# Scan layout rework: block-diagonal inverse table, chunk-major XR layout, wider scan matmuls, and the planner's fp32 matmul cost

A Trainium2 kernel in Tile, reviewed for correctness before it was run.

## The reference

~~~python
import math
import jax, jax.numpy as jnp
from jax import lax
import numpy as np
D_MODEL = 2048
BATCH = 1
SEQ = 512
DEPTH = 1
N_META = 16
CONV_W = D_MODEL // 2
N_CONV_GROUPS = 16
CONV_K = 3
RWKV_W = D_MODEL // 2
HEAD_N = 64
N_RWKV_HEADS = RWKV_W // HEAD_N
DECAY_LORA = 96
AAA_LORA = 96
GATE_LORA = 256
D_FF = 5632
FFN_K = 3
RMS_EPS = 1e-6
GN_EPS = 64e-5
DECAY_SCALE = math.exp(-0.5)
CONV_COLS = 3 * CONV_W
RWKV_COLS = 3 * RWKV_W + DECAY_LORA + AAA_LORA + GATE_LORA
IN_COLS = CONV_COLS + RWKV_COLS
kernel_name = "hymba_conv_rwkv7_hybrid_layer"
def rmsnorm(x, g):
    xf = x.astype(jnp.float32)
    y = xf * lax.rsqrt(jnp.mean(xf * xf, axis=-1, keepdims=True) + RMS_EPS)
    return (y * g.astype(jnp.float32)).astype(x.dtype)
def causal_dwconv(x, w):
    k = w.shape[0]
    seq_len = x.shape[1]
    xp = jnp.pad(x, ((0, 0), (k - 1, 0), (0, 0)))
    y = xp[:, 0:seq_len] * w[0]
    for i in range(1, k):
        y = y + xp[:, i:i + seq_len] * w[i]
    return y
def token_shift(z, mu):
    z_prev = jnp.pad(z, ((0, 0), (1, 0), (0, 0)))[:, :-1]
    return z + (z_prev - z) * mu
def rwkv7_scan(r, w, k, v, a_vec, b_vec):
    bsz, _, h, n = r.shape
    xs = tuple(jnp.swapaxes(t, 0, 1) for t in (r, w, k, v, a_vec, b_vec))
    def step(s, inp):
        r_t, w_t, k_t, v_t, a_t, b_t = inp
        sa = jnp.einsum('bhvk,bhk->bhv', s, a_t)
        s = s * w_t[:, :, None, :] + sa[..., None] * b_t[:, :, None, :] + v_t[..., None] * k_t[:, :, None, :]
        y_t = jnp.einsum('bhvk,bhk->bhv', s, r_t)
        return s, y_t
    s0 = jnp.zeros((bsz, h, n, n), jnp.float32)
    _, ys = lax.scan(step, s0, xs)
    return jnp.swapaxes(ys, 0, 1)
def short_conv_group(zc, conv_w):
    gate_b, gate_c, hx = jnp.split(zc, 3, axis=-1)
    return gate_b * causal_dwconv(gate_c * hx, conv_w)
def rwkv7_group(zr, mu_rwkv, w_decay_up, w0, a_up, a0, g_up, k_k, k_a, r_k, ln_x_w, ln_x_b):
    bsz, seq_len, _ = zr.shape
    zr = token_shift(zr, mu_rwkv)
    o1 = RWKV_W; o2 = 2 * RWKV_W; o3 = 3 * RWKV_W
    o4 = o3 + DECAY_LORA; o5 = o4 + AAA_LORA
    r = zr[..., :o1]
    k = zr[..., o1:o2]
    v = zr[..., o2:o3]
    wd = zr[..., o3:o4]
    ad = zr[..., o4:o5]
    gd = zr[..., o5:]
    f32 = jnp.float32
    log_w = -DECAY_SCALE * jax.nn.sigmoid((w0 + jnp.tanh(wd) @ w_decay_up).astype(f32))
    a = jax.nn.sigmoid(a0 + ad @ a_up)
    g = jax.nn.sigmoid(gd) @ g_up
    hs = (bsz, seq_len, N_RWKV_HEADS, HEAD_N)
    kk = (k * k_k).astype(f32).reshape(hs)
    kk = kk / jnp.maximum(jnp.sqrt(jnp.sum(kk * kk, axis=-1, keepdims=True)), 1e-12)
    k = k * (1.0 + (a - 1.0) * k_a)
    r_h = r.astype(f32).reshape(hs)
    k_h = k.astype(f32).reshape(hs)
    v_h = v.astype(f32).reshape(hs)
    a_h = a.astype(f32).reshape(hs)
    y = rwkv7_scan(r_h, jnp.exp(log_w).reshape(hs), k_h, v_h, -kk, kk * a_h)
    mean = jnp.mean(y, axis=-1, keepdims=True)
    var = jnp.mean(jnp.square(y - mean), axis=-1, keepdims=True)
    y = (y - mean) * lax.rsqrt(var + GN_EPS)
    y = y.reshape(bsz, seq_len, RWKV_W) * ln_x_w.astype(f32) + ln_x_b.astype(f32)
    bonus = jnp.sum(r_h * k_h * r_k.astype(f32), axis=-1, keepdims=True) * v_h
    y = y + bonus.reshape(bsz, seq_len, RWKV_W)
    return (y * g.astype(f32)).astype(zr.dtype)
def conv_glu(x, w_gate_up, conv_ffn, w_down):
    gu = x @ w_gate_up
    gate, up = jnp.split(gu, 2, axis=-1)
    gate = causal_dwconv(gate, conv_ffn)
    return (jax.nn.silu(gate) * up) @ w_down
def setup_inputs(seed: int = 0) -> dict:
    key = jax.random.key(seed)
    ks = jax.random.split(key, 24)
    f32 = jnp.float32
    nrm = lambda k, shape, s: jax.random.normal(k, shape, f32) * s
    d = D_MODEL
    return {
        "x": nrm(ks[0], (BATCH, SEQ, d), 1.0),
        "meta_tokens": nrm(ks[1], (N_META, d), 1.0),
        "g_pre_mix": 1.0 + nrm(ks[2], (d,), 0.05),
        "w_in": nrm(ks[3], (d, IN_COLS), d ** -0.5),
        "conv_w": nrm(ks[4], (CONV_K, CONV_W), CONV_K ** -0.5),
        "mu_rwkv": jax.random.uniform(ks[5], (RWKV_COLS,), f32, 0.1, 0.9),
        "w_decay_up": nrm(ks[6], (DECAY_LORA, RWKV_W), 0.1 * DECAY_LORA ** -0.5),
        "w0": nrm(ks[7], (RWKV_W,), 0.5) - 0.5,
        "a_up": nrm(ks[8], (AAA_LORA, RWKV_W), 0.1 * AAA_LORA ** -0.5),
        "a0": nrm(ks[9], (RWKV_W,), 0.1),
        "g_up": nrm(ks[10], (GATE_LORA, RWKV_W), GATE_LORA ** -0.5),
        "k_k": 0.85 + nrm(ks[11], (RWKV_W,), 0.05),
        "k_a": 1.0 + nrm(ks[12], (RWKV_W,), 0.05),
        "r_k": nrm(ks[13], (N_RWKV_HEADS, HEAD_N), 0.1),
        "ln_x_w": 1.0 + nrm(ks[14], (RWKV_W,), 0.05),
        "ln_x_b": nrm(ks[15], (RWKV_W,), 0.02),
        "w_out": nrm(ks[16], (CONV_W + RWKV_W, d), (CONV_W + RWKV_W) ** -0.5),
        "g_post_mix": 1.0 + nrm(ks[17], (d,), 0.05),
        "g_pre_ffn": 1.0 + nrm(ks[18], (d,), 0.05),
        "w_gate_up": nrm(ks[19], (d, 2 * D_FF), d ** -0.5),
        "conv_ffn": nrm(ks[20], (FFN_K, D_FF), FFN_K ** -0.5),
        "w_down": nrm(ks[21], (D_FF, d), D_FF ** -0.5),
        "g_post_ffn": 1.0 + nrm(ks[22], (d,), 0.05),
    }
def reference(x, meta_tokens, g_pre_mix, w_in, conv_w, mu_rwkv, w_decay_up, w0, a_up, a0,
              g_up, k_k, k_a, r_k, ln_x_w, ln_x_b, w_out, g_post_mix, g_pre_ffn,
              w_gate_up, conv_ffn, w_down, g_post_ffn):
    bsz = x.shape[0]
    meta = jnp.broadcast_to(meta_tokens.astype(x.dtype)[None], (bsz, N_META, x.shape[-1]))
    h = jnp.concatenate([meta, x], axis=1)
    for _ in range(DEPTH):
        n = rmsnorm(h, g_pre_mix)
        z = n @ w_in
        y_conv = short_conv_group(z[..., :CONV_COLS], conv_w)
        y_rwkv = rwkv7_group(z[..., CONV_COLS:], mu_rwkv, w_decay_up, w0, a_up, a0, g_up,
                             k_k, k_a, r_k, ln_x_w, ln_x_b)
        mix = jnp.concatenate([y_conv, y_rwkv], axis=-1) @ w_out
        h = h + rmsnorm(mix, g_post_mix)
        f = conv_glu(rmsnorm(h, g_pre_ffn), w_gate_up, conv_ffn, w_down)
        h = h + rmsnorm(f, g_post_ffn)
    return h[:, N_META:]
_drawn_inputs = setup_inputs
def setup_inputs(seed=0):
    import zlib
    import numpy as np
    out = dict(_drawn_inputs(seed))
    spreads = {}
    factors = {'w_decay_up': 8.0,
     'a_up': 3.415,
     'a0': 2.672,
     'k_k': 8.0,
     'ln_x_w': 3.116,
     'ln_x_b': 7.673}
    for name, (base, spread) in spreads.items():
        noise = np.random.default_rng([zlib.crc32(name.encode()), seed]).standard_normal(out[name].shape)
        drawn = base * np.exp(spread * noise) if base else spread * noise
        out[name] = __import__('jax').numpy.asarray(drawn.astype(out[name].dtype))
    for name, factor in factors.items():
        out[name] = (out[name] * factor).astype(out[name].dtype)
    return out
~~~

## The kernel before

This version passed the check below.

Parts that the change does not touch are left out, as marked.

~~~python
import heapq
import math
from contextlib import ExitStack, contextmanager
import numpy as np
import concourse.bass as bass
import concourse.tile as tile
from concourse import mybir
F32 = mybir.dt.float32
F32R = mybir.dt.float32r
AF = mybir.ActivationFunctionType
ALU = mybir.AluOpType
AX = mybir.AxisListType
PSUM = bass.MemoryType.PSUM
DRAM = bass.MemoryType.DRAM
D = 2048
SEQ = 512
META = 16
L = SEQ + META
KT = D // 128
CW = 1024
NP = 8
C = 32
NC = 17
LP = NC * C
T0 = META - 2
TY = L - T0
FF = 5632
NF = FF // 128
GF = 4
NG = NF // GF
EPS = 1e-6
GN_EPS = 64e-5
DS = math.exp(-0.5)
COLS = {}
NCOL = 0
# ... lines 36 to 40 left out
T_WD, T_AD, T_GD, T_K, T_R, T_V, T_CC, T_CH, T_CB = 0, 1, 2, 4, 12, 20, 28, 36, 44
NT_IN = 52
KORD = (0, 1, 2, 3, 4, 5, 6, 8, 9, 10, 11, 12, 13, 14, 15, 7)
HW = 258
HA = 264
D1, D2, D3, F3 = 1.4, 1.5, 2.75, 0.85
NS, NSE, NDE, ND, SD = 3.0, 3.42, 8.0, 8.15, 13.0
# ... lines 48 to 50 left out
LAG, LATE = 7, 6
PARTS = 3
# ... lines 53 to 55 left out
GSUMS = ((0, 4, 8), (0, 2, 4, 8, 10))
HOP = {"PE": 0.6, "DVE": 0.4, "ACT": 0.4, "POOL": 0.4, "SP": 3.0}
FILL = 9
TRIES = 8
LAND, GAP = 1.2, {"PE": 0.3, "DVE": 0, "ACT": 0, "POOL": 0, "SP": 0}
RANK = dict.fromkeys(("scan", "load", "inv", "ahead", "last", "prep", "lora", "norm", "lorain", "rkv", "conv"), 2)
class Tile:
    def __init__(self, pool, shape, dtype, kw):
        self.pool, self.shape, self.dtype, self.kw = pool, shape, dtype, kw
        self.key = (pool, kw.get("tag", kw.get("name")))
# ... lines 66 to 74 left out
    def get(self):
        if self.real is None:
            self.real = self.pool.real.tile(self.shape, self.dtype, **self.kw)
        return self.real
class View:
# ... lines 80 to 82 left out
    def shape(self):
        return (self.parts,) + self.ids.shape[1:]
    def then(self, name, args, kw, parts, ids):
        return View(self.tile, self.ops + ((name, args, kw),), parts, ids)
    def __getitem__(self, key):
# ... lines 88 to 96 left out
    def rearrange(self, pattern, **kw):
# ... lines 98 to 127 left out
        return self.then("rearrange", (pattern,), kw, self.parts, ids)
    def unsqueeze(self, d):
        return self.then("unsqueeze", (d,), {}, self.parts, np.expand_dims(self.ids, d))
    def to_broadcast(self, shape):
        return self.then("to_broadcast", (shape,), {}, self.parts, self.ids)
    def bitcast(self, dtype):
        return self.then("bitcast", (dtype,), {}, self.parts, self.ids)
    def get(self):
        x = self.tile.get()
        for name, args, kw in self.ops:
            x = getattr(x, name)(*args, **kw)
        return x
    def mask(self):
        if self.tile.pool.space == "psum":
            return 1
        m = np.zeros(self.tile.size, bool)
        m[self.ids.reshape(-1)] = True
        return int.from_bytes(np.packbits(m).tobytes(), "big")
class Pool:
    def __init__(self, plan, real, bufs, space="sbuf"):
        self.plan, self.real, self.bufs, self.space = plan, real, bufs, space
    def tile(self, shape, dtype, **kw):
        if not self.plan.on:
            return self.real.tile(shape, dtype, **kw)
        t = Tile(self, shape, dtype, kw)
        return View(t, (), shape[0], t.ids)
class Engine:
    def __init__(self, plan, name, real):
        self.plan, self.name, self.real = plan, name, real
    def __getattr__(self, op):
        def call(*args, **kw):
            if self.plan.on:
                return self.plan.keep(self, op, args, kw)
            real = [x.get() if isinstance(x, View) else x for x in args]
            return getattr(self.real, op)(*real, **{k: x.get() if isinstance(x, View) else x for k, x in kw.items()})
        return call
class Plan:
# ... lines 165 to 167 left out
    def step(self, rank, pe=None):
        old = self.rank, self.pe_rank
        self.stage += 1
        self.rank, self.pe_rank = rank, rank if pe is None else pe
        yield
        self.rank, self.pe_rank = old
    def keep(self, engine, op, args, kw):
        x = dict(i=len(self.kept), engine=engine, op=op, args=args, kw=kw, stage=self.stage, deps=set(),
                 rank=self.pe_rank if engine.name == "PE" else self.rank)
        outs = [kw["out"]] if "out" in kw else [args[0]]
        ins = [a for a in list(args[0 if "out" in kw else 1:]) + [v for k, v in kw.items() if k != "out"]
               if isinstance(a, View)]
        x["out"], x["ins"] = outs[0], ins
        for a, write in [(a, False) for a in ins] + [(a, True) for a in outs]:
            if isinstance(a, View):
                m = a.mask()
# ... lines 184 to 188 left out
    def slots(self):
        rings, seen = {}, {}
        for x in self.kept:
            for a in [x["out"]] + x["ins"]:
                if isinstance(a, View) and a.tile not in seen and a.tile.pool.space != "dram":
                    seen[a.tile] = True
                    ring = rings.setdefault(a.tile.key, [])
                    if len(ring) < a.tile.bufs:
# ... lines 197 to 206 left out
    def time(self, x):
# ... lines 208 to 212 left out
        if e == "PE":
            if self.mode(x) != (128, 128):
                return 0.055
            return n / 600 + 0.02 if x["args"][1].tile.dtype is F32 else n / 2400 + 0.0115
        if e == "SP":
            return 0.42
        if e == "POOL":
# ... lines 220 to 238 left out
    def mode(self, x):
        w = x["args"][1]
        return tuple(next(i for i in (32, 64, 128) if i >= n) for n in (w.parts, int(np.prod(w.shape[1:]))))
    def two(self, x):
# ... lines 243 to 247 left out
    def land(self, x, issued):
        a = x["out"] if isinstance(x["out"], View) and x["out"].tile.pool.space != "dram" else x["ins"][0]
        n = a.parts * 4
        for s in a.ids.shape[1:]:
            n *= s
        self.pipe = max(self.pipe, issued) + n / 230e3
        return self.pipe + LAND + (2.0 if a.parts == 4 * NC else 0)
    TABLE = {AF.Exp: 1, AF.Sigmoid: 2, AF.Tanh: 2, AF.Abs_reciprocal_sqrt: 3}
    def order(self):
        self.slots()
        units, of, last = [], {}, None
        for x in self.kept:
            pe = x["engine"].name == "PE"
            if pe and last and last[-1]["out"].tile is x["out"].tile and last[-1]["stage"] == x["stage"]:
                last.append(x)
                of[x["i"]] = of[last[0]["i"]]
# ... lines 264 to 278 left out
        for _ in range(TRIES):
            began, ends = self.run(list(zip(self.kind, first)))
            span = max(ends)
            if best is None or span < best[0]:
                best = span, began
            first = self.back(ends)
# ... lines 285 to 306 left out
    def back(self, ends):
# ... lines 308 to 313 left out
        for _ in at:
            t, e = min((free[e] if go[e] else max(free[e], wait[e][0][0]), i, e) for i, e in enumerate(HOP)
                       if go[e] or wait[e])[::2]
            while wait[e] and wait[e][0][0] <= t:
# ... lines 318 to 328 left out
    def run(self, rank):
# ... lines 330 to 338 left out
        for _ in units:
            t, e = min((free[e] if go[e] else max(free[e], wait[e][0][0]), i, e) for i, e in enumerate(HOP)
                       if go[e] or wait[e])[::2]
            while wait[e] and wait[e][0][0] <= t:
# ... lines 343 to 384 left out
def hymba(tc, I, out, ysp=None):
    nc = tc.nc
    plan = Plan(tc)
    V, S, G, PE, SP = (Engine(plan, n, e) for n, e in (("DVE", nc.vector), ("ACT", nc.scalar), ("POOL", nc.gpsimd),
                                                       ("PE", nc.tensor), ("SP", nc.sync)))
    ctx = ExitStack()
    def pool(ctx, name, bufs, kind="sbuf"):
        kw = {} if kind == "sbuf" else {"space": PSUM if kind == "psum" else DRAM}
        return Pool(plan, ctx.enter_context(tc.tile_pool(name=name, bufs=bufs, **kw)), bufs, kind)
# ... lines 394 to 396 left out
    par = cp.tile([128, NCOL], F32, name="par")
    SP.dma_start(par[:, :KT], I["par"][:, :KT])
    ones = cp.tile([128, 128], F32, name="ones")
    z0 = cp.tile([128, 1], F32, name="z0")
    V.memset(z0, 0.0)
    S.activation(out=z0, in_=z0, func=AF.Copy, scale=1.0)
    omu = cp.tile([128, 28 + NP], F32, name="omu")
    def pc(n, i):
        return par[:, COLS[n] + i:COLS[n] + i + 1]
    if ysp is None:
        ysp = dp.tile([KT, 128, TY], F32, name="ysp")
    def wload(src, into=None):
        raw = wp.tile([128, 2 * HW], F32, name="raw", bufs=3)[:, :512]
        hi, lo = into or (wp.tile([128, 512], F32R, name="whi", bufs=3), wp.tile([128, 512], F32R, name="wlo", bufs=3))
        with plan.step(0.5):
            SP.dma_start(raw, src)
            S.copy(hi, raw)
            V.tensor_tensor(out=lo, in0=raw, in1=hi.bitcast(F32), op=ALU.subtract)
        return hi, lo
    def gemm(src, mov, spans, first=None, into=None, kept=None, parts=1):
        for ku in range(KT // 4):
            if kept is not None:
                hi, lo = kept[ku]
            else:
                hi, lo = wload(src[ku], into and into[ku]) if ku or first is None else first
            for k4 in range(4):
                k = ku * 4 + k4
                ws = slice(k4 * 128, k4 * 128 + 128)
                xh, xl = mov[k]
                for pi, (w, x) in enumerate(((hi, xh), (hi, xl), (lo, xh))):
                    for o, a, b in spans:
                        PE.matmul(o, w[:, ws], x[:, a:b], start=(k == 0 and pi == 0),
                                  stop=(k == KT - 1 and pi == 2))
                    if pi == 2 or parts == 3:
# ... lines 431 to 434 left out
    def split(x, hi, lo, scale=None):
        if scale is None:
            S.copy(hi, x)
            V.tensor_tensor(out=lo, in0=x, in1=hi.bitcast(F32), op=ALU.subtract)
        else:
            S.activation(out=hi, in_=x, func=AF.Copy, scale=scale)
            V.scalar_tensor_tensor(out=lo, in0=x, scalar=scale, in1=hi.bitcast(F32), op0=ALU.mult, op1=ALU.subtract)
    def a_tiles(k, n):
        hi = ap.tile([128, L], F32R, name=f"ahi{k}")
        lo = ap.tile([128, L], F32R, name=f"alo{k}")
# ... lines 445 to 449 left out
    def rms(ss, r, m, q, psp, tag, pb=2, eps=None):
        n = r.shape[-1]
        ps = psp.tile([128, 512], F32, name="psn", tag=tag, bufs=pb)[:, :n]
        for i, x in enumerate(ss):
            PE.matmul(ps, ones, x, start=(i == 0), stop=(i == len(ss) - 1))
        if eps is None:
            V.tensor_scalar(out=m, in0=ps, scalar1=1.0 / D, scalar2=EPS, op0=ALU.mult, op1=ALU.add)
        else:
# ... lines 458 to 461 left out
    HL = ((0, 264), (264, 528))
    HY = ((0, 258), (258, TY))
    with ExitStack() as ctx1:
        p1, aux, stp = pool(ctx1, "p1", 1), pool(ctx1, "aux", 2, "psum"), pool(ctx1, "st", 2, "psum")
        cst = p1.tile([128, 64 + 9 * C], F32, name="cst")
        gmask = cst[:, :64]
        smask = cst[:, 64:]
        SUV = []
        for i in range(3):
            t = p1.tile([128, 2, 2, 64], F32, name=f"SUV{i}")
            G.memset(t, 0.0)
            SUV.append(t)
        ATw = p1.tile([128, (2 * NC + 1) * 2 * C], F32, name="AT")
        G.memset(ATw, 0.0)
        AT = ATw[:, :NC * 4 * C].rearrange("r (c p b t) -> r c p b t", c=NC, p=2, b=2)
        X0 = []
        for i in range(2):
            t = p1.tile([128, 2, 2, C], F32, name=f"X0{i}")
            G.memset(t, 0.0)
            X0.append(t)
        xs = []
        ss = []
        for k in range(KT):
            xr = p1.tile([128, LP], F32, name="krv"[k % 3], bufs=2)[:, :L]
# ... lines 486 to 500 left out
            sq = p1.tile([128, LP], F32, name=("sg", "al", "t1", "t2", "t3", "Pi")[k if k < 2 else 2 + k % 4])[:, :L]
# ... lines 502 to 507 left out
        def inproj(t, halves, into=None):
            ps = mp.tile([128, 2, 512], F32, name="mps")
# ... lines 510 to 524 left out
        def shift(ps, mi, o):
            z = p1.tile([128, L], F32, name="z", bufs=2)
            evac(ps, 0, z, HL)
            zm = p1.tile([128, L + 1], F32, name="zm")
# ... lines 529 to 533 left out
        blkr = p1.tile([128, 128], F32R, name="blkr")
        blk = p1.tile([128, L], F32, name="lo")[:, :128]
# ... lines 536 to 543 left out
        def rtile(name):
            return p1.tile([128, LP], F32R, name=name)
        def auxmm(terms, a, b):
            ps = aux.tile([128, 512], F32, name="aux")
            for i, (w, x) in enumerate(terms):
                PE.matmul(ps[:, :b - a], w, x[:, a:b], start=(i == 0), stop=(i == len(terms) - 1))
            return ps[:, :b - a]
        xr_shape = [128, 2, 2, NC, 64]
        lox = []
        def lora_in(t):
            if t == T_WD:
                wad = p1.tile(xr_shape, F32R, name="XR", bufs=2).rearrange("p a b c d -> p (a b c d)")
                wd, ad = inproj(t, HL), inproj(T_AD, HL, [
                    (wad[:, 1024 * i:1024 * i + 512], wad[:, 1024 * i + 512:1024 * i + 1024]) for i in range(KT // 4)])
                for _ in range(KT):
                    next(wd)
                    yield
                    if _ >= LAG:
                        next(ad)
                        yield
                for _ in range(max(0, LAG - LATE)):
                    next(ad)
                    yield
                ps0 = yield from wd
                rstd = p1.tile([128, L], F32, name="rstd")
                m, q = p1.tile([128, LP], F32, name="t1"), p1.tile([128, LP], F32, name="t2")
                for a, b in HL:
                    rms([x[:, a:b] for x in ss], rstd[:, a:b], m[:, a:b], q[:, a:b], aux, "aux")
                norm1.append(rstd)
                both = p1.tile(xr_shape, F32R, name="XR", bufs=2).rearrange("p a b c d -> p (a b c d)")
                lox.extend([both[:, i * L:i * L + L] for i in (2 * n, 2 * n + 1)] for n in range(4))
                tb = p1.tile([128, 2 * C * C + C], F32, name="tb")
                o = tb[:, :L]
# ... lines 577 to 582 left out
            else:
                o = p1.tile([128, 2 * C * C + C], F32, name="tb")[:, :L]
# ... lines 585 to 587 left out
        lsp = [[dp.tile([128, L], F32, name=f"l{n}{P}") for n in range(4)] for P in range(NP)]
        def lora(P, n):
            m = 128 if n < 2 else 256
            i = (P + n) % 2
            w = p1.tile([128, 2, 9 - i, 64], F32R, name=f"BK{i}").rearrange("p a b c -> p (a b c)")
            hi, lo = w[:, :m], w[:, 512:512 + m]
            raw = []
            for k in range(m // 128):
                raw.append(p1.tile([128, 128], F32, name="lr", bufs=2))
# ... lines 597 to 602 left out
            for k in range(m // 128):
                x, ws = lox[n + k], slice(128 * k, 128 * k + 128)
                terms += [(hi[:, ws], x[0]), (hi[:, ws], x[1]), (lo[:, ws], x[0])]
            o = p1.tile([128, L], F32, name="lo")
            for a, b in HL:
# ... lines 608 to 610 left out
                else:
                    S.copy(o[:, a:b], ps)
            SP.dma_start(lsp[P][n], o)
            yield (0.66 if n < 2 else 1.32), 0
        def chunked(x):
            return x.rearrange("p (c s) -> p c s", s=C)
        st = {}
        def rkv(P):
            for nm, T in (("k", T_K), ("r", T_R), ("v", T_V)):
                o = p1.tile([128, LP], F32, name=nm, bufs=2)
# ... lines 621 to 623 left out
        def prep(P):
            s, p = P // 2, P % 2
            if p == 0:
                st["s", s] = (p1.tile([128, 2, 2, NC, 64], F32, name="XR", bufs=2),
                              p1.tile([128, 2, NC], F32, name="PC", bufs=2))
            XR, PC = st["s", s]
            k, r, v = st.pop(("k", P)), st.pop(("r", P)), st.pop(("v", P))
            sg = p1.tile([128, LP], F32, name="sg")
            G.memset(sg[:, L:], 0.0)
            SP.dma_start(sg[:, :L], lsp[P][0])
            al = p1.tile([128, LP], F32, name="al")
# ... lines 635 to 640 left out
            Pp = p1.tile([128, NC, C + 1], F32, name="PP")
            G.memset(Pp[:, :, 0:1], 1.0)
            S.activation(out=Pp[:, :, 1:], in_=chunked(cs), func=AF.Exp, scale=-DS)
            G.tensor_scalar(out=PC[:, p], in0=Pp[:, :, C], scalar1=1.0, scalar2=None, op0=ALU.mult)
            Pi = p1.tile([128, LP], F32, name="Pi")
            S.activation(out=Pi, in_=cs, func=AF.Exp, scale=DS)
            kk = p1.tile([128, LP], F32, name="sg")
            S.activation(out=kk, in_=k, func=AF.Copy, scale=pc("k_k", P))
            t1 = p1.tile([128, LP], F32, name="t1")
            S.activation(out=t1, in_=kk, func=AF.Square)
            bk = p1.tile([128, NC, 64], F32, name="bk")
            G.tensor_scalar(out=bk[:, :, C:], in0=chunked(al), scalar1=pc("k_a", P), scalar2=omu[:, 28 + P:29 + P],
                            op0=ALU.mult, op1=ALU.add)
            G.tensor_tensor(out=chunked(k), in0=chunked(k), in1=bk[:, :, C:], op=ALU.mult)
            x = parts(t1, rtile("t3"), rtile("t2"))
            yield 0, PD1
            t2 = p1.tile([128, LP], F32, name="t2")
            for a, b, ps in blocksum(x):
                V.tensor_scalar(out=t2[:, a:b], in0=ps, scalar1=1e-24, scalar2=None, op0=ALU.max)
            t3 = p1.tile([128, LP], F32, name="t3")
            rsqrt_guess(t2[:, :L], t3[:, :L], t1[:, :L])
            V.scalar_tensor_tensor(out=t3[:, :L], in0=kk[:, :L], scalar=-0.5, in1=t3[:, :L], op0=ALU.mult,
                                   op1=ALU.mult)
            V.scalar_tensor_tensor(out=kk[:, :L], in0=t1[:, :L], scalar=-3.0, in1=t3[:, :L], op0=ALU.add,
                                   op1=ALU.mult)
            G.tensor_tensor(out=al, in0=kk, in1=al, op=ALU.mult)
            for h in range(2):
                q = slice(64 * h, 64 * h + 64)
                V.scalar_tensor_tensor(out=XR[q, h, p, :, :C], in0=chunked(kk[q]), scalar=-1.0,
                                       in1=Pp[q, :, :C], op0=ALU.mult, op1=ALU.mult)
            for h in range(2):
                q = slice(64 * h, 64 * h + 64)
                G.tensor_tensor(out=XR[q, h, p, :, C:], in0=chunked(r[q]), in1=Pp[q, :, 1:], op=ALU.mult)
            V.tensor_tensor(out=bk[:, :, :C], in0=chunked(k), in1=chunked(Pi), op=ALU.mult)
            V.tensor_tensor(out=bk[:, :, C:], in0=chunked(al), in1=chunked(Pi), op=ALU.mult)
            br = p1.tile([128, LP], F32, name="t3")
            V.scalar_tensor_tensor(out=br[:, :L], in0=r[:, :L], scalar=pc("r_k", P), in1=k[:, :L], op0=ALU.mult, op1=ALU.mult)
            x = parts(br, rtile("t1"), rtile("t2"))
            yield 0.45, PD2
            pt = p1.tile([128, NC, C], F32, name="Pi")
            for c0 in range(0, NC, 8):
                n = min(8, NC - c0)
                ps = aux.tile([128, 8, 64], F32, name="aux")
                for c in range(c0, c0 + n):
                    for h in range(2):
                        q = slice(64 * h, 64 * h + 64)
                        o = slice(64 - 64 * h, 128 - 64 * h)
                        PE.matmul(ps[o, c - c0], bk[q, c], XR[q, h, p, c], start=True, stop=True)
                for h in range(2):
                    o = slice(96 - 64 * h, 128 - 64 * h)
                    V.transpose(pt[32 - 32 * h:64 - 32 * h, c0:c0 + n], ps[o, :n, :C])
                    o = slice(64 - 64 * h, 128 - 64 * h)
                    V.tensor_tensor(out=XR[o, h, p, c0:c0 + n], in0=ps[o, :n],
                                    in1=gmask[o].unsqueeze(1).to_broadcast([64, n, 64]), op=ALU.mult)
                yield 0.05 * n * 2, PD3
            if p == 0:
                st["d1", s] = dp.tile([4 * NC, C, C], F32, name="d1", bufs=2)
            for h in range(2):
                SP.dma_start(st["d1", s][2 * h * NC + p:2 * (h + 1) * NC:2].rearrange("c s t -> s c t"),
                             pt[32 - 32 * h:64 - 32 * h])
            for h in range(2):
                q = slice(64 * h, 64 * h + 64)
                G.tensor_tensor(out=XR[q, h, p, 1:], in0=XR[q, h, p, 1:],
                                in1=PC[q, p, :NC - 1].unsqueeze(2).to_broadcast([64, NC - 1, 64]), op=ALU.mult)
            b_ = br[:, :L]
            for a, b, ps in blocksum(x):
                V.tensor_tensor(out=b_[:, a:b], in0=ps, in1=v[:, a:b], op=ALU.mult)
# ... lines 708 to 710 left out
            bt = p1.tile([128, NC, 2, C], F32, name="bt", bufs=2)
            V.transpose(bt.rearrange("p c j s -> p (c j s)"), bk.rearrange("p c j -> p (c j)"))
            vt = p1.tile([128, LP], F32, name="vt", bufs=2)
            V.transpose(vt, v)
            st["m", P] = bt, vt
            yield 0.45, 0
        CH = ((0, 9), (9, NC))
        def moves(s, i):
            c0, c1 = CH[i]
            BK = p1.tile([128, 2, 9 - i, 64], F32, name=f"BK{i}")
            VT = p1.tile([128, 9 - i, 64], F32, name=f"VT{i}")
            st["f", s, i] = BK, VT
            for p in range(2):
                bt, vt = st["m", 2 * s + p]
                for h in range(2):
                    for f in range(2):
                        if i and h and f:
                            st["moved", 2 * s + p] = True
                        q = 2 * h + f
                        r = slice(32 * q, 32 * q + 32)
                        f = 32 * f
                        for j in range(2):
                            o = 64 - 64 * h + 32 * j
                            S.copy(BK[o:o + 32, p, :c1 - c0, f:f + 32], bt[r, c0:c1, j])
                        o = 64 - 64 * h + 32 * p
                        S.copy(VT[o:o + 32, :c1 - c0, f:f + 32], chunked(vt[r])[:, c0:c1])
                        yield
        def inverses(s, i):
            c0, c1 = CH[i]
            d2 = st["d2", s]
            for h in range(2):
                for b in range(2):
                    o = 64 * h + 32 * b
                    SP.dma_start(AT[o:o + 32, c0:c1, :, b].rearrange("s c p t -> s (c p) t"),
                                 d2[2 * (h * NC + c0):2 * (h * NC + c1)].rearrange("q s t -> s q t"))
        def piece(s, i, n):
            if ("g", s, i) not in st:
                st["g", s, i] = moves(s, i)
# ... lines 749 to 759 left out
        def inverse(s):
            d1 = st["d1", s]
            d2 = dp.tile([4 * NC, C, C], F32, name="d2", bufs=2)
            NQ = 4 * NC
            yield 0, I1 + I2
            H = C // 2
            tb = p1.tile([128, 2 * C * C + C], F32, name="tb")[:NQ]
# ... lines 767 to 769 left out
            tm = p1.tile([128, 512], F32, name="tm")[:NQ]
# ... lines 771 to 774 left out
            def prod(o, a, b):
                nj, nk = b.shape[1], b.shape[2]
                ni = 512 // (nk * nj)
                for i in range(0, a.shape[1], ni):
                    m = tm[:, :512].rearrange("q (i j k) -> q i j k", i=ni, j=nj)
                    V.tensor_tensor(out=m, in0=a[:, i:i + ni].unsqueeze(2).to_broadcast([NQ, ni, nj, nk]),
                                    in1=b.unsqueeze(1).to_broadcast([NQ, ni, nj, nk]), op=ALU.mult)
                    V.tensor_reduce(out=o[:, i:i + ni], in_=m, axis=AX.X, op=ALU.add)
            bd, td = blocks(bb), blocks(tt)
            for j in range(1, H):
                m = tm[:, :2 * j * j].rearrange("q (b i c) -> q b i c", b=2, i=j)
                V.tensor_tensor(out=m, in0=td[:, :, :j, :j],
                                in1=bd[:, :, j, :j].unsqueeze(2).to_broadcast([NQ, 2, j, j]), op=ALU.mult)
                V.tensor_reduce(out=td[:, :, :j, j], in_=m, axis=AX.X, op=ALU.add)
            bf = bb[:, :C * C].rearrange("q (s t) -> q s t", s=C)
            tf = tt[:, :C * C].rearrange("q (s t) -> q s t", s=C)
            Q = H // 2
            w, b, x = bf[:, :H, H:], bf[:, H:, :H], bf[:, H:, H:]
            S.copy(x, tf[:, H:, H:].rearrange("q k j -> q j k"))
            prod(w[:, Q:], tf[:, Q:H, Q:H], b[:, :, Q:])
            prod(w[:, :Q], tf[:, :Q, :H], b)
            prod(tf[:, :H, H:H + Q], w[:, :, :Q], x[:, :Q, :Q])
            prod(tf[:, :H, H + Q:], w, x[:, Q:])
            yield 0, I4[s]
            SP.dma_start(d2.rearrange("q s t -> q (s t)"), tt[:, :C * C])
            st["d2", s] = d2
            yield 0, I5
        def scan(s):
            XR, PC = st.pop(("s", s))
            yield 0, 0.5
            f = F3 if s == NP // 2 - 1 else 1
            yt = p1.tile([128, 2, L], F32, name="yt", bufs=2)
            for c in range(NC):
                cur, nxt = SUV[c % 3], SUV[(c + 1) % 3]
                b, c0 = (0, 0) if c < CH[1][0] else (1, CH[1][0])
                BK, VT = st["f", s, b]
                for h in range(2):
                    o = 64 - 64 * h
                    for p in range(2):
                        G.tensor_scalar(out=cur[o:o + 32, p, h], in0=VT[o + 32 * p:o + 32 * p + 32, c - c0], scalar1=1.0,
                                        scalar2=None, op0=ALU.mult)
                    if c == 0:
                        G.memset(cur[64 * h:64 * h + 64, :, h], 0.0)
                xp = stp.tile([128, 2, 2, C], F32, name="st")
                for p in range(2):
                    PE.matmul(xp[:, p], cur[:, p], XR[:, :, p, c, :C], start=True, stop=True)
                x0 = X0[c % 2]
                for h in range(2):
                    q = slice(64 * h, 64 * h + 64)
                    V.transpose(x0[q, :, h], xp[q, :, h])
                yield 0.2, D1 * f
                up = stp.tile([128, 2, 2, C], F32, name="st")
                for p in range(2):
                    w = 2 * C * (2 * c + p)
                    PE.matmul(up[:, p], ATw[:, w:w + 128], x0[:, p], start=True, stop=True)
                for h in range(2):
                    o = 96 - 64 * h
                    for b in range(2):
                        S.copy(cur[o:o + 32, :, h, C * b:C * b + C], up[C * b:C * b + C, :, h])
                yield 0.2, D2 * f
                if c == 1:
                    inverses(s, 1)
# ... lines 837 to 840 left out
                elif c > 8:
                    st["late", s] = True
                if c < NC - 1:
                    sp = stp.tile([128, 2, 64], F32, name="st")
                    for h in range(2):
                        q = slice(64 * h, 64 * h + 64)
                        o = slice(64 - 64 * h, 128 - 64 * h)
                        if c:
                            if not h:
                                s0 = p1.tile([128, 2, 64], F32, name="s0")
                            G.tensor_tensor(out=s0[q], in0=cur[q, :, h],
                                            in1=PC[q, :, c - 1].unsqueeze(2).to_broadcast([64, 2, 64]), op=ALU.mult)
                        for p in range(2):
                            PE.matmul(sp[q, p], BK[o, p, c - c0], cur[o, p, h], start=True, stop=True)
                    for h in range(2):
                        q = slice(64 * h, 64 * h + 64)
                        if c:
                            V.tensor_tensor(out=nxt[q, :, h], in0=sp[q], in1=s0[q], op=ALU.add)
                        else:
                            V.tensor_copy(nxt[q, :, h], sp[q])
                yp = stp.tile([128, 2, 2, C], F32, name="st")
                for p in range(2):
                    PE.matmul(yp[:, p], cur[:, p], XR[:, :, p, c, C:], start=True, stop=True)
                n = min(C, L - c * C)
                for h in range(2):
                    q = slice(64 * h, 64 * h + 64)
                    S.copy(yt[q, :, c * C:c * C + n], yp[q, :, h, :n])
                if c == CH[0][1] - 1:
                    st["half", s] = True
                yield 0.75, D3 * f
            for p in range(2):
                st["y", 2 * s + p] = yt[:, p]
        def norm(s):
            for p in range(2):
                yield from head_norm(2 * s + p, ("sg", "t1", "t2", "t3"))
        def head_norm(P, tags):
            def room(i, dtype=F32):
                return p1.tile([128, L if tags[i] == "lo" else LP], dtype, name=tags[i])
            ahead = P >= NP - 2
            if ahead:
                if P % 2:
                    t = p1.tile(xr_shape, F32, name="XR", bufs=2).rearrange("p a b c d -> p (a b c d)")
                else:
                    t = p1.tile([128, 2 * C * C + C], F32, name="tb")
                bv, g = t[:, :L], t[:, L:2 * L]
# ... lines 886 to 906 left out
            if not ahead:
                bv = p1.tile([128, L], F32, name="lo")
                SP.dma_start(bv, lsp[P][3])
            V.scalar_tensor_tensor(out=yc, in0=yc, scalar=pc("lnw", P), in1=bv, op0=ALU.mult, op1=ALU.add)
            if not ahead:
                g = p1.tile([128, L], F32, name="lo")
# ... lines 913 to 915 left out
            else:
                o = p1.tile([128, LP], F32, name="k", bufs=2)[:, T0:L]
# ... lines 918 to 921 left out
        HC = ((T0 - 2, T0 - 2 + 258), (T0 + 256, L))
        def conv(j):
            zc = p1.tile([128, TY + 2], F32, name="zm")
            evac((yield from inproj(T_CC + j, HC)), T0 - 2, zc, HC)
            zh = p1.tile([128, TY + 2], F32, name="z", bufs=2)
            evac((yield from inproj(T_CH + j, HC)), T0 - 2, zh, HC)
            G.tensor_tensor(out=zc, in0=zc, in1=zh, op=ALU.mult)
            HB = ((T0, T0 + 258), (T0 + 258, L))
            ps = yield from inproj(T_CB + j, HB)
            u = p1.tile([128, TY], F32, name="lo")
# ... lines 932 to 935 left out
            zb = p1.tile([128, TY], F32, name="z", bufs=2)
# ... lines 937 to 1014 left out
        for i, k in enumerate(KORD):
            if k in ylast:
                yr = ylast[k]
            else:
                yr = p1.tile([128, LP], F32, name="rv"[i % 2], bufs=2)[:, :TY]
# ... lines 1020 to 1024 left out
    with tc.tile_pool(name="p2", bufs=1) as p2, tc.tile_pool(name="ps2", bufs=1, space=PSUM) as ps2:
        WB = {"R": 5, "H": 3, "O": 3}
        h = p2.tile([128, KT, TY], F32, name="acc", bufs=1)
        hsp = dp.tile([KT + 1, 128, SEQ], F32, name="hsp")
        def two():
            return p2.tile([128, 2, 258], F32, name="q", bufs=3)
        def small(n=258):
            return two()[:, 0, :n]
        def wide(name="raw"):
            if name == "raw":
                return wp.tile([128, 2 * HW], F32, name="raw", bufs=3)
            return p2.tile([128, 2 * HW], F32, name=name, bufs=1)
        def big(tag, dtype=F32R):
            return p2.tile([128, 1024], dtype, name=tag, bufs=WB[tag])
# ... lines 1039 to 1047 left out
        WIN = ((0, 258), (256, TY))
# ... lines 1049 to 1078 left out
        for m in range(KT - 3):
            t = mp.tile([128, 2, 512], F32, name="mps")
# ... lines 1081 to 1084 left out
        with tc.manual_schedule(engines={mybir.EngineType.PE}):
            last = []
            for n, m in enumerate(range(KT - 3, KT)):
                kw = p2.tile([128, KT // 4, 2, 512], F32R, name=f"tt{n}", bufs=1)
                keep = [(kw[:, ku, 0], kw[:, ku, 1]) for ku in range(KT // 4)]
                if n == 0:
                    ps = [ps2.tile([128, 512], F32, name="u", bufs=2) for _ in range(2)]
                else:
                    t = mp.tile([128, 2, 512], F32, name="mps")
# ... lines 1094 to 1109 left out
            H = KT // 2
            def block(n):
                return p2.tile([128, H, 2, 258], F32R, name=f"tt{n}", bufs=1)
# ... lines 1113 to 1143 left out
            def chain(f, zg, up, i0=0, i1=2, s=None):
# ... lines 1145 to 1148 left out
                def half3(x):
                    return x[:, w].rearrange("p (i t) -> p i t", t=256)
                def c0():
                    G.tensor_tensor(out=z3[:, :, :258], in0=z3[:, :, :258], in1=r3[:, :, :258], op=ALU.mult)
                def c1():
                    if "u" not in s:
                        s["u"] = wide()
# ... lines 1156 to 1170 left out
                def c4():
                    if f not in hid:
                        if f % GF < 3:
                            hid[f] = [wp.tile([128, 512], F32R, name=n, bufs=3) for n in ("whi", "wlo")]
                        else:
                            hid[f] = [p2.tile([128, 2 * HW], F32R, name=n, bufs=1)[:, :SEQ] for n in ("hxh", "hxl")]
# ... lines 1177 to 1183 left out
            def first(f, n):
                t = mp.tile([128, 2, 512], F32, name="mps")
                u = ps2.tile([128, 512], F32, name="u", bufs=2)
# ... lines 1187 to 1193 left out
            for b in range(4):
                def pair(n):
                    return [wp.tile([128, 512], F32R, name=n, bufs=3) for _ in range(2)]
                w0.append(parted(load(I["w_gu"][0, b]), None if b < 3 else pair("whi"), None if b < 3 else pair("wlo")))
            for b in range(4):
                if b % 2 == 0:
                    t = p2.tile([128, 2, 2, 1024], F32R, name=f"tt{b // 2}", bufs=1)
# ... lines 1201 to 1262 left out
            for f in (2, 3):
                t = mp.tile([128, 2, 512], F32, name="mps")
                ff.append(([t[:, i, :258] for i in range(2)],
                           [ps2.tile([128, 512], F32, name="du"[f - 2], bufs=2)[:, :256] for _ in range(2)]))
# ... lines 1267 to 1291 left out
            acc = p2.tile([128, KT, SEQ], F32, name="acc", bufs=1)
# ... lines 1293 to 1296 left out
            def seven(f):
# ... lines 1298 to 1331 left out
                def unit(raw, x, bank, post, go=False):
# ... lines 1333 to 1335 left out
                    def pe():
                        if bank is None:
                            o = ps2.tile([128, 512], F32, name="u", bufs=2)[:, :258]
                        else:
                            if not go:
                                s["xy", bank] = mp.tile([128, 2, 512], F32, name="mps")
# ... lines 1342 to 1391 left out
            def down(g, n):
# ... lines 1393 to 1399 left out
                def pe():
                    u["o"] = [ps2.tile([128, 512], F32, name="ud"[n % 2], bufs=2) for _ in range(2)]
# ... lines 1402 to 1429 left out
            HS = SEQ // 2
# ... lines 1431 to 1440 left out
            def last_down(a, b, after):
                def bank(m):
                    return ps2.tile([128, 512], F32, name="ud"[m % 2], bufs=2)[:, :b - a]
# ... lines 1444 to 1452 left out
            hh = [p2.tile([128, H, SEQ], F32, name=f"tt{n}", bufs=1) for n in range(2)]
            m2 = p2.tile([128, SEQ], F32, name="tt2", bufs=1)
# ... lines 1455 to 1507 left out
def layout(np, inp):
    A = {k: np.asarray(v) for k, v in inp.items()}
# ... lines 1510 to 1526 left out
    r["w_down"] = A["w_down"].reshape(NG, GF, 128, KT // 2, 2, 128).transpose(0, 3, 2, 4, 1, 5).reshape(
        NG, KT // 2, 128, 1024)
    def up(w):
        w = w.reshape(-1, NP, 128).transpose(1, 0, 2)
        return np.concatenate([w, np.zeros((NP, 128 - w.shape[1], 128), w.dtype)], axis=1)
# ... lines 1532 to 1553 left out
def kernel(**inputs):
# ... lines 1555 to 1559 left out
    I = {k: nc.dram_tensor(k + "_dram", v.shape, mybir.dt.from_np(v.dtype), kind="ExternalInput").ap()
         for k, v in arrays.items()}
    out = nc.dram_tensor("out_dram", (KT, 128, SEQ), F32, kind="ExternalOutput").ap()
# ... lines 1563 to 1568 left out
~~~

## The change

The chunked RWKV scan is reorganised so that one matmul per chunk forms the right-hand sides of all four heads with tokens on partitions, and a second applies all four 32×32 inverses through a block-diagonal table. XR becomes chunk-major, `[128, NC, 2, 2, 2, C]`, so each chunk's 128 columns are a contiguous stationary operand. The vector transposes of `xp` disappear, and the output product is computed per head into its own 64 partitions so that one copy drains it. The planner's fp32 matmul estimate is updated to match.

~~~diff
--- before.py
+++ after.py
@@ -212,9 +212,9 @@
         psum = any(a.tile.pool.space == "psum" for a in x["ins"])
         if e == "PE":
             if self.mode(x) != (128, 128):
                 return 0.055
-            return n / 600 + 0.02 if x["args"][1].tile.dtype is F32 else n / 2400 + 0.0115
+            return max(0.222, n / 600 + 0.004) if x["args"][1].tile.dtype is F32 else n / 2400 + 0.0115
         if e == "SP":
             return 0.42
         if e == "POOL":
             if op == "memset":
@@ -470,16 +470,10 @@
         for i in range(3):
             t = p1.tile([128, 2, 2, 64], F32, name=f"SUV{i}")
             G.memset(t, 0.0)
             SUV.append(t)
-        ATw = p1.tile([128, (2 * NC + 1) * 2 * C], F32, name="AT")
-        G.memset(ATw, 0.0)
-        AT = ATw[:, :NC * 4 * C].rearrange("r (c p b t) -> r c p b t", c=NC, p=2, b=2)
-        X0 = []
-        for i in range(2):
-            t = p1.tile([128, 2, 2, C], F32, name=f"X0{i}")
-            G.memset(t, 0.0)
-            X0.append(t)
+        AT = p1.tile([128, NC, 2, 2, C], F32, name="AT")
+        G.memset(AT, 0.0)
         xs = []
         ss = []
         for k in range(KT):
             xr = p1.tile([128, LP], F32, name="krv"[k % 3], bufs=2)[:, :L]
@@ -547,13 +541,13 @@
             ps = aux.tile([128, 512], F32, name="aux")
             for i, (w, x) in enumerate(terms):
                 PE.matmul(ps[:, :b - a], w, x[:, a:b], start=(i == 0), stop=(i == len(terms) - 1))
             return ps[:, :b - a]
-        xr_shape = [128, 2, 2, NC, 64]
+        xr_shape = [128, NC, 2, 2, 2, C]
         lox = []
         def lora_in(t):
             if t == T_WD:
-                wad = p1.tile(xr_shape, F32R, name="XR", bufs=2).rearrange("p a b c d -> p (a b c d)")
+                wad = p1.tile(xr_shape, F32R, name="XR", bufs=2).rearrange("r c a p h t -> r (c a p h t)")
                 wd, ad = inproj(t, HL), inproj(T_AD, HL, [
                     (wad[:, 1024 * i:1024 * i + 512], wad[:, 1024 * i + 512:1024 * i + 1024]) for i in range(KT // 4)])
                 for _ in range(KT):
                     next(wd)
@@ -569,9 +563,9 @@
                 m, q = p1.tile([128, LP], F32, name="t1"), p1.tile([128, LP], F32, name="t2")
                 for a, b in HL:
                     rms([x[:, a:b] for x in ss], rstd[:, a:b], m[:, a:b], q[:, a:b], aux, "aux")
                 norm1.append(rstd)
-                both = p1.tile(xr_shape, F32R, name="XR", bufs=2).rearrange("p a b c d -> p (a b c d)")
+                both = p1.tile(xr_shape, F32R, name="XR", bufs=2).rearrange("r c a p h t -> r (c a p h t)")
                 lox.extend([both[:, i * L:i * L + L] for i in (2 * n, 2 * n + 1)] for n in range(4))
                 tb = p1.tile([128, 2 * C * C + C], F32, name="tb")
                 o = tb[:, :L]
                 shift(ps0, t, o)
@@ -623,9 +617,9 @@
                 st[nm, P] = o
         def prep(P):
             s, p = P // 2, P % 2
             if p == 0:
-                st["s", s] = (p1.tile([128, 2, 2, NC, 64], F32, name="XR", bufs=2),
+                st["s", s] = (p1.tile(xr_shape, F32, name="XR", bufs=2),
                               p1.tile([128, 2, NC], F32, name="PC", bufs=2))
             XR, PC = st["s", s]
             k, r, v = st.pop(("k", P)), st.pop(("r", P)), st.pop(("v", P))
             sg = p1.tile([128, LP], F32, name="sg")
@@ -665,13 +659,13 @@
                                    op1=ALU.mult)
             G.tensor_tensor(out=al, in0=kk, in1=al, op=ALU.mult)
             for h in range(2):
                 q = slice(64 * h, 64 * h + 64)
-                V.scalar_tensor_tensor(out=XR[q, h, p, :, :C], in0=chunked(kk[q]), scalar=-1.0,
+                V.scalar_tensor_tensor(out=XR[q, :, 0, p, h], in0=chunked(kk[q]), scalar=-1.0,
                                        in1=Pp[q, :, :C], op0=ALU.mult, op1=ALU.mult)
             for h in range(2):
                 q = slice(64 * h, 64 * h + 64)
-                G.tensor_tensor(out=XR[q, h, p, :, C:], in0=chunked(r[q]), in1=Pp[q, :, 1:], op=ALU.mult)
+                G.tensor_tensor(out=XR[q, :, 1, p, h], in0=chunked(r[q]), in1=Pp[q, :, 1:], op=ALU.mult)
             V.tensor_tensor(out=bk[:, :, :C], in0=chunked(k), in1=chunked(Pi), op=ALU.mult)
             V.tensor_tensor(out=bk[:, :, C:], in0=chunked(al), in1=chunked(Pi), op=ALU.mult)
             br = p1.tile([128, LP], F32, name="t3")
             V.scalar_tensor_tensor(out=br[:, :L], in0=r[:, :L], scalar=pc("r_k", P), in1=k[:, :L], op0=ALU.mult, op1=ALU.mult)
@@ -684,25 +678,27 @@
                 for c in range(c0, c0 + n):
                     for h in range(2):
                         q = slice(64 * h, 64 * h + 64)
                         o = slice(64 - 64 * h, 128 - 64 * h)
-                        PE.matmul(ps[o, c - c0], bk[q, c], XR[q, h, p, c], start=True, stop=True)
+                        PE.matmul(ps[o, c - c0], bk[q, c], XR[q, c, :, p, h], start=True, stop=True)
                 for h in range(2):
                     o = slice(96 - 64 * h, 128 - 64 * h)
                     V.transpose(pt[32 - 32 * h:64 - 32 * h, c0:c0 + n], ps[o, :n, :C])
                     o = slice(64 - 64 * h, 128 - 64 * h)
-                    V.tensor_tensor(out=XR[o, h, p, c0:c0 + n], in0=ps[o, :n],
-                                    in1=gmask[o].unsqueeze(1).to_broadcast([64, n, 64]), op=ALU.mult)
+                    V.tensor_tensor(out=XR[o, c0:c0 + n, :, p, h], in0=ps[o, :n].rearrange("q c (a t) -> q c a t", a=2),
+                                    in1=gmask[o].rearrange("q (a t) -> q a t", a=2).unsqueeze(1).to_broadcast(
+                                        [64, n, 2, C]), op=ALU.mult)
                 yield 0.05 * n * 2, PD3
             if p == 0:
                 st["d1", s] = dp.tile([4 * NC, C, C], F32, name="d1", bufs=2)
             for h in range(2):
                 SP.dma_start(st["d1", s][2 * h * NC + p:2 * (h + 1) * NC:2].rearrange("c s t -> s c t"),
                              pt[32 - 32 * h:64 - 32 * h])
             for h in range(2):
                 q = slice(64 * h, 64 * h + 64)
-                G.tensor_tensor(out=XR[q, h, p, 1:], in0=XR[q, h, p, 1:],
-                                in1=PC[q, p, :NC - 1].unsqueeze(2).to_broadcast([64, NC - 1, 64]), op=ALU.mult)
+                xd = XR[q, 1:, :, p, h]
+                G.tensor_tensor(out=xd, in0=xd, in1=PC[q, p, :NC - 1].unsqueeze(2).unsqueeze(3).to_broadcast(
+                    [64, NC - 1, 2, C]), op=ALU.mult)
             b_ = br[:, :L]
             for a, b, ps in blocksum(x):
                 V.tensor_tensor(out=b_[:, a:b], in0=ps, in1=v[:, a:b], op=ALU.mult)
             SP.dma_start(lsp[P][3], b_)
@@ -738,12 +734,12 @@
         def inverses(s, i):
             c0, c1 = CH[i]
             d2 = st["d2", s]
             for h in range(2):
-                for b in range(2):
-                    o = 64 * h + 32 * b
-                    SP.dma_start(AT[o:o + 32, c0:c1, :, b].rearrange("s c p t -> s (c p) t"),
-                                 d2[2 * (h * NC + c0):2 * (h * NC + c1)].rearrange("q s t -> s q t"))
+                for p in range(2):
+                    o = 64 * p + 32 * h
+                    SP.dma_start(AT[o:o + 32, c0:c1, p, h],
+                                 d2[2 * (h * NC + c0) + p:2 * (h * NC + c1):2].rearrange("c s t -> s c t"))
         def piece(s, i, n):
             if ("g", s, i) not in st:
                 st["g", s, i] = moves(s, i)
             with plan.step(2):
@@ -814,24 +810,21 @@
                         G.tensor_scalar(out=cur[o:o + 32, p, h], in0=VT[o + 32 * p:o + 32 * p + 32, c - c0], scalar1=1.0,
                                         scalar2=None, op0=ALU.mult)
                     if c == 0:
                         G.memset(cur[64 * h:64 * h + 64, :, h], 0.0)
-                xp = stp.tile([128, 2, 2, C], F32, name="st")
+                xp = stp.tile([128, 2, 2, 64], F32, name="st")
+                PE.matmul(xp, XR[:, c, 0].rearrange("r p h t -> r (p h t)"), cur, start=True, stop=True)
+                x0 = p1.tile([128, 64], F32, name="x0", bufs=2)
                 for p in range(2):
-                    PE.matmul(xp[:, p], cur[:, p], XR[:, :, p, c, :C], start=True, stop=True)
-                x0 = X0[c % 2]
-                for h in range(2):
-                    q = slice(64 * h, 64 * h + 64)
-                    V.transpose(x0[q, :, h], xp[q, :, h])
+                    for h in range(2):
+                        q = slice(64 * p + 32 * h, 64 * p + 32 * h + 32)
+                        S.copy(x0[q], xp[q, p, h])
                 yield 0.2, D1 * f
-                up = stp.tile([128, 2, 2, C], F32, name="st")
+                up = stp.tile([128, 64], F32, name="st")
+                PE.matmul(up, AT[:, c].rearrange("r p h t -> r (p h t)"), x0, start=True, stop=True)
                 for p in range(2):
-                    w = 2 * C * (2 * c + p)
-                    PE.matmul(up[:, p], ATw[:, w:w + 128], x0[:, p], start=True, stop=True)
-                for h in range(2):
-                    o = 96 - 64 * h
-                    for b in range(2):
-                        S.copy(cur[o:o + 32, :, h, C * b:C * b + C], up[C * b:C * b + C, :, h])
+                    for h in range(2):
+                        S.copy(cur[96 - 64 * h:128 - 64 * h, p, h], up[64 * p + 32 * h:64 * p + 32 * h + 32])
                 yield 0.2, D2 * f
                 if c == 1:
                     inverses(s, 1)
                 if c < 4:
@@ -857,15 +850,15 @@
                         if c:
                             V.tensor_tensor(out=nxt[q, :, h], in0=sp[q], in1=s0[q], op=ALU.add)
                         else:
                             V.tensor_copy(nxt[q, :, h], sp[q])
-                yp = stp.tile([128, 2, 2, C], F32, name="st")
+                yp = stp.tile([128, 2, C], F32, name="st")
                 for p in range(2):
-                    PE.matmul(yp[:, p], cur[:, p], XR[:, :, p, c, C:], start=True, stop=True)
+                    for h in range(2):
+                        q = slice(64 * h, 64 * h + 64)
+                        PE.matmul(yp[q, p], cur[:, p, h], XR[:, c, 1, p, h], start=True, stop=True)
                 n = min(C, L - c * C)
-                for h in range(2):
-                    q = slice(64 * h, 64 * h + 64)
-                    S.copy(yt[q, :, c * C:c * C + n], yp[q, :, h, :n])
+                S.copy(yt[:, :, c * C:c * C + n], yp[:, :, :n])
                 if c == CH[0][1] - 1:
                     st["half", s] = True
                 yield 0.75, D3 * f
             for p in range(2):
@@ -878,9 +871,9 @@
                 return p1.tile([128, L if tags[i] == "lo" else LP], dtype, name=tags[i])
             ahead = P >= NP - 2
             if ahead:
                 if P % 2:
-                    t = p1.tile(xr_shape, F32, name="XR", bufs=2).rearrange("p a b c d -> p (a b c d)")
+                    t = p1.tile(xr_shape, F32, name="XR", bufs=2).rearrange("r c a p h t -> r (c a p h t)")
                 else:
                     t = p1.tile([128, 2 * C * C + C], F32, name="tb")
                 bv, g = t[:, :L], t[:, L:2 * L]
                 SP.dma_start(bv, lsp[P][3])
~~~

## The check

The check is the build for the chip, then a run in the instruction-level simulator with its race detector on. The run must end, and the outputs must be finite and agree with the reference within bounds. The ways it can end:

A. it passes
B. a data race: two accesses to the same memory (SBUF, PSUM or DRAM) that nothing orders, a PSUM bank conflict among them
C. a semaphore race: a wait that different increments can meet, or an increment or clear that is not ordered with a wait and can change what the wait sees
D. deadlock or hang: instructions wait on each other for ever, whether the build finds the cycle, the simulator stops, or the run times out
E. NaN or inf turns up in an output or on the way
F. wrong values: finite, but they differ from the reference by more than the check allows
G. a read of memory that was never written or still holds another tile's data, or an access out of bounds
H. the build refuses the kernel: no space, an operand or instruction that the hardware rules do not allow, or a check of the builder such as low-precision accumulation
I. the chip stops the program with an error

## The review, before the run

**XR layout (most rewritten).** Both shapes hold 17·256 = 4352 floats, so the `XR` tag keeps its size. The flat uses reach 4096 (`wad`) and 8·528 = 4224 (`both`), which fit.
- The axes are (c, a, p, h, t), with a=0 for the decayed key and a=1 for r.
- Rows `q` are filled by the `XR[q, :, 0, p, h]` and `XR[q, :, 1, p, h]` writes. Rows `o` are filled by the masked product over all c and both a.
- Both p are written by the two `prep` calls, so every byte is written before `scan` reads it.
- The moving operand `XR[q, c, :, p, h]` streams (a, t), so `ps` columns are a·32+t. This matches `gmask` split as `(a t)` and the unchanged `ps[o, :n, :C]` transpose.
- PC scaling still comes after the `ps` matmuls in code order, over the same elements.

**First product.** `xp[(p h t), (p' h' v)]` is XR[:, c, 0]ᵀ·cur.
- Only the diagonal blocks `xp[q, p, h]` with q = 64p+32h are copied. Each sums over all 128 rows exactly as before.
- Cross-head blocks are finite and never read.
- Stale U rows of `cur` start at zero from the memset and meet the same mask as before.
- N = 256 fp32 is 1 KiB, which fits one bank.

**Second product.** AT is zeroed by `G.memset(AT, 0.0)`, and `inverses` writes only `AT[64p+32h:+32, c, p, h]`.
- The source index is 2(h·NC+c)+p, the order in which `d1` was written. The stepped slice has c1−c0 entries for both p, and its last stop is 4·NC.
- Orientation is [s, t], as before. `up[64p+32h+t, v]` goes to `cur[96-64h+t, p, h, v]`, the U rows.
- The 32-aligned partition moves on ScalarE have precedent in `moves`.

**Output product.** Four K=128, M=64 matmuls write `yp[q, p]`.
- Each is its own start/stop group, so clearing written bits loses no partial sum.
- The two h write different quadrants, which the Trainium skill's PSUM page permits within one bank.
- All 128×2×32 values are written before the single copy. `yt` keeps rows (h v); the last trip copies n = 528−512 = 16.

**Buffers and ordering.**
- The `st` ring still takes xp, up, sp and yp in that order, with two banks.
- `x0` now rotates through two slots. All four 32-row groups are written before `up` reads them, and a slot is next needed two chunks later.
- The U write follows the `xp` read through x0 and up, so there is no write-after-read hole in `cur`.
- AT rewrites for the next scan are tracked against the PE reads. The new read covers only block c; the old window also covered the next block.
- No manual semaphores are added. The cost formula changes only the order the planner picks, under the same dependency masks and slot rings.

**Space.** AT shrinks from 2240 to 2176 floats per partition and the x0 buffers from 256 to 128.

**Operand rules.** The new `tensor_tensor` forms have three free dimensions, as `prod` already does. The AT memset has four contiguous ones. The stationary views `r (p h t)` are contiguous.

**Numerics.** All scan operands remain plain F32 and the contracted terms are the same. Padding tokens reach the inverse as they did before.

**Least trusted place.** `PE.matmul(ps[o, c - c0], bk[q, c], XR[q, c, :, p, h], ...)` has a [64, 64] output against a [64, 2, 32] moving view. A builder that compared shapes rather than element counts would refuse it. A multi-dimensional stationary operand was already accepted by free size (`cur[:, p]` in the old code), so a count check is likely. The (128, 64) array tile at column 64 for `yp` is the other form with no visible precedent, but column tiling by output partition covers it.

Chances: A 0.84, B 0.02, C 0.01, D 0.03, E 0.01, F 0.03, G 0.02, H 0.04, I 0.00.

Forecast: A

## The result

The version passed the check. It also gave the right result on a Trainium2 chip.

## Which parts matter

Each of these was run through the same check:

- the change without its part at lines 551 to 573 (from `xr_shape = [128, 2, 2, NC, 64]`) of the kernel before: was refused by the build ("IndexError: index 2 is out of bounds for axis 1 with size 2 /   line 1557, in kernel: hymba(tc, I, out) /   line 981, in hymba: cost, delay = next(t[2])")
- the change without its part at lines 673 to 694 (from `G.tensor_tensor(out=XR[q, h, p, :, C:], in0=chunked(r[q]), in1=Pp[q, :`) of the kernel before: was refused by the build ("IndexError: index 2 is out of bounds for axis 3 with size 2 /   line 1556, in kernel: hymba(tc, I, out) /   line 980, in hymba: cost, delay = next(t[2])")

## Why

The version passed because the old and new forms contract the same terms, and every place that uses the new axis order agrees on it.

**XR layout.** The axes are (c, a, p, h, t).
- Rows `q` are filled at a=0 by `out=XR[q, :, 0, p, h]` and at a=1 by `out=XR[q, :, 1, p, h]`. Rows `o` are filled by `out=XR[o, c0:c0 + n, :, p, h]`.
- The reader `XR[q, c, :, p, h]` streams (a, t), so `ps` columns 0 to 31 are still what `V.transpose(..., ps[o, :n, :C])` wants.
- Two runs with a part left out show the coupling. With the old `xr_shape`, the build reported index 2 out of bounds for axis 1 with size 2, which fits `XR[q, c, :, p, h]` at c = 2. With the old r write, matmul and masked write of `prep` on the new shape it reported axis 3, which fits the old `XR[q, h, p, c]` at c = 2.
- The messages do not name the inner line; that matching is by index and axis. Both runs stopped in `next(t[2])`, so neither reached the simulator.

**First product.** `PE.matmul(xp, XR[:, c, 0]..., cur)` computes all 16 head pairs, and only `xp[q, p, h]` with q starting at 64p+32h is copied. Each such block sums the same 128 rows as the old product, transposed. This is why the two vector transposes could go. The output is 256 fp32 per partition, half a bank.

**Second product.** `G.memset(AT, 0.0)` clears the table once, and `inverses` writes only the diagonal blocks `AT[o:o + 32, c0:c1, p, h]` with `o = 64 * p + 32 * h`.
- The off-diagonal zeros therefore last through all scans.
- The source `2 * (h * NC + c0) + p`, step 2, follows the order of the `d1` write and gives c1−c0 blocks for either p.
- Dropping the memset would leave never-written operands. Swapping p and h in `o` would stay in bounds, put blocks off the diagonal and give wrong values (both not run).

**Order on `cur` and `x0`.** The U write to `cur[96-64h:128-64h, p, h]` comes after `up`, which needs `x0`, which needs `xp`, which read `cur`. So the read of the old U rows is over. All four 32-row groups of `x0` are written before `up` reads it. With `bufs=2` a slot returns two chunks later, after its `up`.

**The `st` ring.** It has two slots, taken as xp, up, sp, yp, with no sp on the last trip. `sp` takes the slot of `xp`, whose readers are the x0 copies. `yp` takes the slot of `up`, whose readers are the U copies; on the last trip, which has no `sp`, it takes that of `xp`. Both sets of copies precede in code order and wait for nothing later, so there is no cycle.

**Output product.** `yp[q, p]` is written by four groups that each start and stop. The Trainium skill's page "PSUM — Partial Sum Buffer" says a group's first matmul clears status bits and not data, so the start at p=1 leaves the finished p=0 values alone. Had one output been summed over two matmuls, the second without a start, and the other p of the same h started between them, the partial sum would have been lost (not run). The four groups together fill all 128 partitions before the single `S.copy`.

**Cost formula.** It changes only the order that the planner picks, under the same masks and slot rings.

**Not settled.** No run isolates the scan rewrite, the AT rewrite, the `yp` rewrite or the cost formula. Whether each would pass alone was not run. `gmask` is filled in lines left out, so the zero weight on stale U rows rests on the version before, which read the same masked columns and passed. Whether the change is faster is not shown.

## On a chip

The stated run on a Trainium2 chip gave the right result, so the builder's acceptance of the mixed operand shapes and the (128, 64) output placement holds there too. PSUM contention matters on a chip because the skill's PSUM page says engines meeting in one bank and quadrant raise an error rather than stall. The check already looks for it, since it counts a PSUM bank conflict among the data races, and it reported none.

## The review in hindsight

The forecast of A was right. The step that decided it was following each XR write and read through (c, a, p, h, t), and then noticing that only the diagonal blocks of `xp` are ever copied, so the widened matmul adds no term.

The place called least trusted, a [64, 64] output against a [64, 2, 32] moving view, was accepted by the build. The precedent offered for it was weak: `cur[:, p]` was a stationary operand, whereas the doubt concerned the moving one against the output.

One step was thin. "The `st` ring still takes xp, up, sp and yp in that order, with two banks" gives the order but not why two slots suffice. The reason is that the readers of `xp` and `up` all come before `sp` and `yp` and wait for nothing later.

## What to carry to other kernels

When a shared tile's axes are reordered, list every writer, reader and whole-tile view and move them in one edit; both runs with a part of the XR change left out were refused by the build. Those refusals came as index 2 on an axis of size 2, so trips 0 and 1 were in bounds: bounds checks catch a stale index order only when some index outgrows its axis, and axes of equal size need checking by hand. When matmuls of one tile are split into several start/stop groups in one PSUM bank, check that each group is finished before another starts in its quadrants, since a start clears status bits there and not data.
